# A change to a kernel

A Trainium2 kernel in Tile. Each change is traced through the code before it is run; then its result is given, and at the end why.

## The inputs

From the reference program:

~~~python
D_MODEL = 1024
BATCH = 1
SEQ = 1024
DEPTH = 2
N_A_LAYERS = DEPTH // 2
N_B_LAYERS = DEPTH - N_A_LAYERS
DN_HEADS = 8
DN_HEAD_DIM = D_MODEL // DN_HEADS
DN_WIDTH = DN_HEADS * DN_HEAD_DIM
CONV_K = 4
DN_CHUNK = 64
DA_HEADS = 8
DA_HEAD_DIM = D_MODEL // (2 * DA_HEADS)
DA_V_DIM = 2 * DA_HEAD_DIM
DA_QK_WIDTH = 2 * DA_HEADS * DA_HEAD_DIM
DA_WIDTH = DA_HEADS * DA_V_DIM
Q_BLOCK = 128
N_GROUPS = 4
EXPERTS_PER_GROUP = 8
N_EXPERTS = N_GROUPS * EXPERTS_PER_GROUP
TOP_K = 2
EXPERT_FF = D_MODEL // 2
MOE_BLOCK = 128
ALPHA = (2 * DEPTH) ** 0.25
BETA_INIT = (8 * DEPTH) ** -0.25
LN_EPS = 1e-5
RMS_EPS = 1e-6
kernel_name = 'yoco_deltanet_diffattn_hier_moe'
_drawn_inputs = setup_inputs
def setup_inputs(seed: int = 0) -> dict:
    key = jax.random.key(seed)
    ks = jax.random.split(key, 24)
    f32 = jnp.float32
    D = D_MODEL
    def nrm(k, shape, scale):
        return jax.random.normal(k, shape, f32) * scale
    in_a = 4 * DN_WIDTH + 2 * DN_HEADS
    x = nrm(ks[0], (BATCH, SEQ, D), 1.0)
    a_w_in = nrm(ks[1], (N_A_LAYERS, D, in_a), D ** -0.5)
    a_conv_w = nrm(ks[2], (N_A_LAYERS, CONV_K, 3 * DN_WIDTH), CONV_K ** -0.5)
    a_a_log = jnp.log(jax.random.uniform(ks[3], (N_A_LAYERS, DN_HEADS), f32, 1.0, 16.0))
    dt = jnp.exp(jax.random.uniform(ks[4], (N_A_LAYERS, DN_HEADS), f32, math.log(1e-3), math.log(1e-1)))
    a_dt_bias = dt + jnp.log(-jnp.expm1(-dt))
    a_norm_w = 1.0 + nrm(ks[5], (N_A_LAYERS, DN_HEAD_DIM), 0.02)
    a_w_out = nrm(ks[6], (N_A_LAYERS, DN_WIDTH, D), DN_WIDTH ** -0.5 * BETA_INIT)
    kv_w = nrm(ks[7], (D, DA_QK_WIDTH + DA_WIDTH), D ** -0.5)
    b_w_q = nrm(ks[8], (N_B_LAYERS, D, DA_QK_WIDTH), D ** -0.5)
    b_lambda = nrm(ks[9], (N_B_LAYERS, 4, DA_HEAD_DIM), 0.1)
    b_subln_w = 1.0 + nrm(ks[10], (N_B_LAYERS, DA_V_DIM), 0.02)
    b_w_out = nrm(ks[11], (N_B_LAYERS, DA_WIDTH, D), DA_WIDTH ** -0.5 * BETA_INIT)
    ln_mix_g = 1.0 + nrm(ks[12], (DEPTH, D), 0.02)
    ln_mix_b = nrm(ks[13], (DEPTH, D), 0.02)
    ln_ffn_g = 1.0 + nrm(ks[14], (DEPTH, D), 0.02)
    ln_ffn_b = nrm(ks[15], (DEPTH, D), 0.02)
    moe_w_group = nrm(ks[16], (DEPTH, D, N_GROUPS), D ** -0.5)
    moe_w_expert = nrm(ks[17], (DEPTH, D, N_EXPERTS), D ** -0.5)
    moe_w13 = nrm(ks[18], (DEPTH, N_EXPERTS, D, 2 * EXPERT_FF), D ** -0.5)
    moe_w2 = nrm(ks[19], (DEPTH, N_EXPERTS, EXPERT_FF, D), EXPERT_FF ** -0.5 * BETA_INIT)
    return {'x': x, 'a_w_in': a_w_in, 'a_conv_w': a_conv_w, 'a_a_log': a_a_log, 'a_dt_bias': a_dt_bias,
            'a_norm_w': a_norm_w, 'a_w_out': a_w_out, 'kv_w': kv_w, 'b_w_q': b_w_q, 'b_lambda': b_lambda,
            'b_subln_w': b_subln_w, 'b_w_out': b_w_out, 'ln_mix_g': ln_mix_g, 'ln_mix_b': ln_mix_b,
            'ln_ffn_g': ln_ffn_g, 'ln_ffn_b': ln_ffn_b, 'moe_w_group': moe_w_group,
            'moe_w_expert': moe_w_expert, 'moe_w13': moe_w13, 'moe_w2': moe_w2}
def setup_inputs(seed=0):
    import zlib
    import numpy as np
    out = dict(_drawn_inputs(seed))
    spreads = {}
    factors = {'a_norm_w': 6.844, 'b_lambda': 8.0, 'b_subln_w': 7.778}
    for name, (base, spread) in spreads.items():
        noise = np.random.default_rng([zlib.crc32(name.encode()), seed]).standard_normal(out[name].shape)
        drawn = base * np.exp(spread * noise) if base else spread * noise
        out[name] = __import__('jax').numpy.asarray(drawn.astype(out[name].dtype))
    for name, factor in factors.items():
        out[name] = (out[name] * factor).astype(out[name].dtype)
    return out
~~~

## The kernel

This version passes the check below. Parts that the changes do not touch are left out, as marked.

~~~python
import math
from contextlib import ExitStack
import numpy as np
import concourse.bass as bass
import concourse.tile as tile
from concourse import mybir
F32 = mybir.dt.float32
F32R = mybir.dt.float32r
BF16 = mybir.dt.bfloat16
I32 = mybir.dt.int32
U32 = mybir.dt.uint32
AF = mybir.ActivationFunctionType
OP = mybir.AluOpType
AX = mybir.AxisListType
PSUM = bass.MemoryType.PSUM
P = 128
D = 1024
T = 1024
KT = 8
NT = 8
H = 8
NE = 32
FF = 512
ALPHA = 4.0 ** 0.25
LN_EPS = 1e-5
RMS_EPS = 1e-6
LAM_INIT = 0.8 - 0.6 * math.exp(-0.3)
NEG = -1e30
FB = (5, 6, 6, 6, 7, 7, 8, 3)
F1, F2, F3, F4, F5 = 1, 1, 2, 1, 1
LEVELS = (2, 4, 8, 16, 32, 64)
CONST_COLS = {}
# ... lines 33 to 66 left out
def row_bc(ap, n):
    return bass.AP(tensor=ap.tensor, offset=ap.offset, ap=[[0, P], [1, n]])
def setup(c):
    nc = c.nc
    cols = c.ins["consts"].shape[1]
    c.ct = c.cp.tile([P, cols], F32, name="ct")
# ... lines 73 to 77 left out
    c.cb = c.cp.tile([P, 2 * P + 2], BF16, name="cb")
# ... lines 79 to 82 left out
    c.lg8 = c.cp.tile([P, NT, 8], F32, name="lg8")
    nc.gpsimd.memset(c.lg8, -3e38)
    c.el = c.cp.tile([P, NT, NE], F32, name="el")
    c.gates = c.cp.tile([P, NT, 2], F32, name="gates")
    c.xidx = c.cp.tile([P, 256], I32, name="xidx")
    c.yidx = c.cp.tile([P, 256], I32, name="yidx")
    c.ovl = c.cp.tile([1, 2, 17], I32, name="ovl")
def split(c, h, l, src):
    c.nc.scalar.copy(h, src)
    c.nc.vector.tensor_tensor(l, src, h.bitcast(F32), OP.subtract)
def mm3(c, out, ah, al, bh, bl, first, last):
    mm = c.nc.tensor.matmul
    mm(out, ah, bh, start=first, stop=False)
    mm(out, ah, bl, start=False, stop=False)
    mm(out, al, bh, start=False, stop=last)
def layer_norm_tile(c, a, g, b, dst):
    nc = c.nc
    st = c.lnp.tile([P, 2, 6], F32, name="ln_st")
    for k in range(2):
        nc.vector.bn_stats(st[:, k, :], a[:, k * 512:(k + 1) * 512])
    mv = c.lnp.tile([P, 2], F32, name="ln_mv")
    nc.vector.bn_aggr(mv, st)
    sd = c.lnp.tile([P, 2], F32, name="ln_sd")
# ... lines 106 to 115 left out
def phase_a(c, h1_dram):
    nc, tc, ins = c.nc, c.tc, c.ins
    with ExitStack() as es:
        sp = es.enter_context(tc.tile_pool(name="a_small", bufs=1))
        xp = es.enter_context(tc.tile_pool(name="a_x", bufs=1))
        wk_es = es.enter_context(ExitStack())
        wp = wk_es.enter_context(tc.tile_pool(name="a_w", bufs=2))
        wk = wk_es.enter_context(tc.tile_pool(name="a_wk", bufs=1))
        ps = wk_es.enter_context(tc.tile_pool(name="a_ps", bufs=2, space=PSUM))
        cw = sp.tile([P, 24, 4], F32, name="cw")
        nc.scalar.dma_start(cw, ins["conv_w"])
        prm = sp.tile([P, 2, H], F32, name="prm")
        nc.scalar.dma_start(prm[:, 0], row_bc(ins["a_log"], H))
        nc.scalar.dma_start(prm[:, 1], row_bc(ins["dt_bias"], H))
        nw = sp.tile([P, 1], F32, name="nw")
        nc.scalar.dma_start(nw, ins["norm_w"])
        wb = sp.tile([P, KT, 16], F32, name="wb")
        nc.scalar.dma_start(wb, ins["w_ba"])
        wbh = sp.tile([P, KT, 16], F32R, name="wbh")
        wbl = sp.tile([P, KT, 16], F32R, name="wbl")
        split(c, wbh, wbl, wb)
        xh, xl = [], []
        for k in range(KT):
            raw = c.raw.tile([P, T], F32, tag="raw", name="raw")
            nc.sync.dma_start(raw, ins["xT"][k * P:(k + 1) * P])
            h = xp.tile([P, T], F32R, tag=f"xh{k}", name=f"xh{k}")
            l = xp.tile([P, T], F32R, tag=f"xl{k}", name=f"xl{k}")
# ... lines 143 to 146 left out
        def decay_setup():
            bT = wk.tile([16, T], F32, tag="s", name="bT", bufs=5)
            for half in range(2):
                sl = slice(half * 512, (half + 1) * 512)
                pb = ps.tile([16, 512], F32, tag="iv", name="pb")
                for k in range(KT):
                    mm3(c, pb, wbh[:, k], wbl[:, k], xh[k][:, sl], xl[k][:, sl], k == 0, k == KT - 1)
                nc.scalar.copy(bT[:, sl], pb)
            pb = ps.tile([P, NT, 16], F32, tag="iv", name="pb")
            for t in range(NT):
                nc.tensor.transpose(pb[:, t], bT[:, t * P:(t + 1) * P], c.ident[:16, :16])
            y = sp.tile([P, NT, 2, H], F32, name="y")
            pbv = pb.rearrange("p t (a h) -> p t a h", a=2)
            nc.vector.tensor_scalar(y[:, :, 0], pbv[:, :, 0], -1.0, None, op0=OP.mult)
            nc.vector.tensor_tensor(y[:, :, 1], pbv[:, :, 1], prm[:, None, 1, :].to_broadcast([P, NT, H]), OP.add)
            e = scratch("e", shape=(P, NT, 2, H))
            nc.vector.scalar_tensor_tensor(e, y, -1.0, y, op0=OP.mult, op1=OP.max)
            nc.scalar.activation(e, e, AF.Exp, scale=-1.0)
            nc.vector.tensor_scalar(y, y, 0.0, None, op0=OP.max)
            z = scratch("z", shape=(P, NT, 2, H))
            nc.vector.tensor_scalar(z, e, 2.0, None, op0=OP.add)
            nc.vector.reciprocal(z, z)
            nc.vector.tensor_tensor(z, z, e, OP.mult)
            nc.vector.tensor_tensor(e, z, z, OP.mult)
            acc = scratch("acc", shape=(P, NT, 2, H))
            nc.vector.tensor_scalar(acc, e, 2.0 / 17.0, 2.0 / 15.0, op0=OP.mult, op1=OP.add)
            for m in (13.0, 11.0, 9.0, 7.0, 5.0, 3.0, 1.0):
                nc.vector.tensor_tensor(acc, acc, e, OP.mult)
                nc.vector.tensor_scalar(acc, acc, 2.0 / m, None, op0=OP.add)
            nc.vector.tensor_tensor(acc, acc, z, OP.mult)
            nc.vector.tensor_tensor(y, y, acc, OP.add)
            nc.scalar.activation(prm[:, 0], prm[:, 0], AF.Exp)
            g = sp.tile([P, NT, H], F32, name="g")
            nc.vector.scalar_tensor_tensor(g, y[:, :, 1], -1.0, prm[:, None, 0, :].to_broadcast([P, NT, H]),
                                           op0=OP.mult, op1=OP.mult)
            beta = sp.tile([P, NT, H], F32, name="beta")
            nc.scalar.activation(beta, y[:, :, 0], AF.Exp, scale=-1.0)
            pg = ps.tile([P, 2, NT * H], F32, tag="iv", name="pg")
            gf = g.rearrange("p t h -> p (t h)")
            nc.tensor.matmul(pg[:, 0], c.tri, gf, start=True, stop=True)
            nc.tensor.matmul(pg[:, 1], c.ones, gf, start=True, stop=True)
            gc = sp.tile([P, NT, H], F32, name="gc")
            nc.vector.tensor_copy(gc.rearrange("p t h -> p (t h)"), pg[:, 0])
            glast = sp.tile([P, NT, H], F32, name="glast")
            nc.scalar.activation(glast.rearrange("p t h -> p (t h)"), pg[:, 1], AF.Exp)
            a1 = sp.tile([P, NT, H], F32, name="a1")
            nc.vector.tensor_tensor(a1, gc, y[:, :, 0], OP.subtract)
            a2 = sp.tile([P, NT, H], F32, name="a2")
            nc.vector.tensor_tensor(a2.rearrange("p t h -> p (t h)"), pg[:, 1], gc.rearrange("p t h -> p (t h)"),
                                    OP.subtract)
            dk.update(beta=beta, glast=glast, gc=gc, a1=a1, a2=a2)
        def scratch(name, dt=F32, shape=(P, T)):
            return wk.tile(list(shape), dt, tag="s", name=name, bufs=5)
        pieces = [(n, hd) for hd in range(H) for n in ("k", "q", "z", "v")]
        base = {"q": 0, "k": 8, "v": 16, "z": 24}
        raws, whs, made = {}, {}, {}
        post = []
        def load_w(i):
            if i < len(pieces):
                n, hd = pieces[i]
                raw = c.raw.tile([P, KT, P], F32, tag="raw", name="raw")
                nc.sync.dma_start(raw, ins["w_in"][base[n] + hd])
                raws[i] = raw
        def split_w(i):
            if i < len(pieces):
                h = wp.tile([P, KT, P], F32R, name="wh")
                l = wp.tile([P, KT, P], F32R, name="wl")
                whs[i] = (h, l)
                split(c, h, l, raws.pop(i))
        def conv_post(idx, pr, dst, key):
            a = scratch("cv")
            nc.scalar.activation(a, pr[:, 1:1 + T], AF.Copy, scale=cw[:, idx, 0:1])
            yield
            for j in range(1, 4):
                for s in (0, 512):
                    nc.vector.scalar_tensor_tensor(a[:, s:s + 512], pr[:, 1 + j + s:513 + j + s], cw[:, idx, j:j + 1],
                                                   a[:, s:s + 512], op0=OP.mult, op1=OP.add)
                    yield
            nc.scalar.activation(dst, a.rearrange("p (t i) -> p t i", i=P), AF.Silu)
            n, hd = key
            if n in ("k", "q"):
                kq = made["kq", hd]
                m = 0 if n == "k" else 1
                if n == "k":
                    made["sm", hd] = wk.tile([P, 8, NT], F32, name="sm", bufs=2)
                sm = made["sm", hd]
                lnr = sm[:, 0:2]
                rowG, rowA, colb, ekb, ekd, kdb = (sm[:, i] for i in range(2, 8))
                sq = scratch("sq")
                nc.scalar.activation(sq.rearrange("p (t i) -> p t i", i=P), kq[:, :, m, :], AF.Square)
                yield
                pn = ps.tile([P, NT], F32, tag="sc", name="pn")
                for t in range(NT):
                    nc.tensor.matmul(pn[:, t:t + 1], sq[:, t * P:(t + 1) * P], c.ones[:, 0:1], start=True, stop=True)
                    if t % 3 == 2:
                        yield
                yield
                nc.scalar.activation(lnr[:, m], pn, AF.Ln, bias=c.rms_eps, scale=1.0)
                yield
                nc.vector.tensor_scalar(lnr[:, m], lnr[:, m], -0.5, None, op0=OP.mult)
                if n == "k":
                    nc.vector.tensor_tensor(rowG, lnr[:, 0], dk["a1"][:, :, hd], OP.add)
                    nc.vector.tensor_tensor(colb, lnr[:, 0], dk["gc"][:, :, hd], OP.subtract)
                    nc.vector.tensor_tensor(kdb, lnr[:, 0], dk["a2"][:, :, hd], OP.add)
                    yield
                    nc.scalar.activation(ekb, rowG, AF.Exp)
                    nc.scalar.activation(ekd, kdb, AF.Exp)
                else:
                    nc.vector.scalar_tensor_tensor(rowA, lnr[:, 1], -0.5 * math.log(128.0), dk["gc"][:, :, hd],
                                                   op0=OP.add, op1=OP.add)
            done.add(key)
            yield
        def run_post():
            while post:
                try:
                    next(post[0])
                    return
                except StopIteration:
                    post.pop(0)
        def proj_stream():
            for i in range(3):
                load_w(i)
            split_w(0)
            for i, (n, hd) in enumerate(pieces):
                while i >= limit[0]:
                    run_post()
                    yield
                load_w(i + 3)
                h, l = whs.pop(i)
                idx = base[n] + hd
                if n == "z":
                    zT = wk.tile([P, T], F32, name="zT", bufs=2)
                    made["z", hd] = zT
                else:
                    pr = wk.tile([P, T + 4], F32, name="pr", bufs=2)
                    nc.gpsimd.memset(pr[:, 0:4], 0.0)
                    if n == "k":
                        made["kq", hd] = wk.tile([P, NT, 2, P], F32, name="kq", bufs=2)
                    if n == "v":
                        made["v", hd] = wk.tile([P, NT, P], F32, name="vT")
                    dst = made["v", hd] if n == "v" else made["kq", hd][:, :, 0 if n == "k" else 1, :]
                for half in range(2):
                    pj = ps.tile([P, 512], F32, name="pj")
                    s = slice(half * 512, (half + 1) * 512)
                    for k in range(KT):
                        mm3(c, pj, h[:, k], l[:, k], xh[k][:, s], xl[k][:, s], k == 0, k == KT - 1)
                        if half == 0 and k == 3:
                            split_w(i + 1)
                        if k < KT - 1:
                            run_post()
                            yield
                    if n == "z":
                        nc.scalar.activation(zT[:, s], pj, AF.Silu)
                    else:
                        nc.scalar.copy(pr[:, 4 + half * 512:4 + (half + 1) * 512], pj)
                    if half == 1 and n != "z":
                        post.append(conv_post(idx, pr, dst, (n, hd)))
                    yield
        done = set()
        limit = [0]
        def delta_stream():
            for hd in range(H):
                yield from delta(hd)
        def delta(hd):
            kq = made.pop(("kq", hd))
            sm = made.pop(("sm", hd))
            rowG, rowA, colb, ekb, ekd, kdb = (sm[:, i] for i in range(2, 8))
            G = wk.tile([P, NT, P], F32, name="G")
            at = wk.tile([P, NT, P], F32, name="at")
            qd = wk.tile([P, NT, P], F32, name="qd")
            exs = []
            for gr in range(2):
                sl = slice(gr * 4, gr * 4 + 4)
                ex = scratch("ex", shape=(P, 4, 2, P))
                er = scratch("er", shape=(P, 4, P))
                for m, row, msk in ((0, rowG, c.mst), (1, rowA, c.min)):
                    pt = ps.tile([P, 4, P], F32, name="tr")
# ... lines 324 to 336 left out
            for gr in range(2):
                for i in range(0, 4, 2):
                    pk = ps.tile([P, 2, 2, P], F32, tag="iv", name="pk")
# ... lines 340 to 346 left out
            U = wk.tile([P, NT, P], F32, name="U")
            Tm = wk.tile([P, NT, P], F32, name="Tm")
# ... lines 349 to 352 left out
            kb = wk.tile([P, NT, P], F32, name="kb")
            kd = wk.tile([P, NT, P], F32, name="kd")
            for gr in range(2):
                sl = slice(gr * 4, gr * 4 + 4)
                pt = ps.tile([P, 4, P], F32, name="tr")
# ... lines 358 to 364 left out
            vb = wk.tile([P, NT, P], F32, name="vb")
            vT = made.pop(("v", hd))
            for gr in range(2):
                sl = slice(gr * 4, gr * 4 + 4)
                pt = ps.tile([P, 4, P], F32, name="tr")
# ... lines 370 to 373 left out
            def flip(dst, src, gr):
                pt = ps.tile([P, 4, P], F32, name="tr")
                for i in range(4):
                    nc.tensor.transpose(pt[:, i], src[:, gr * 4 + i, :], c.ident)
                nc.scalar.copy(dst[:, gr * 4:gr * 4 + 4], pt)
# ... lines 379 to 382 left out
            for s in LEVELS:
                tv = Tm.rearrange("p n (b w s) -> p n b w s", w=2, s=s)
                msk = getattr(c, f"m{s}")[:, None, :].to_broadcast([P, 4, 64])
                X = wk.tile([P, NT, 64], F32, name="X")
                for gr in range(2):
                    px = ps.tile([P, 4, 64], F32, tag="iv", name="px")
# ... lines 389 to 393 left out
                for gr in range(2):
                    px = ps.tile([P, 4, 64], F32, tag="iv", name="px")
# ... lines 396 to 404 left out
            wT = wk.tile([P, NT, P], F32, name="wT")
            for gr in range(2):
                pt = ps.tile([P, 4, P], F32, name="tr")
# ... lines 408 to 413 left out
            S = None
            pv = ps.tile([P, 4, P], F32, name="sc")
            nc.tensor.matmul(pv[:, 0], U[:, 0], vb[:, 0], start=True, stop=True)
            for t in range(NT):
                vn = wk.tile([P, P], F32, name="vn", bufs=2)
                nc.vector.tensor_copy(vn, pv[:, 0])
                yield F4
                if t < NT - 1:
                    nc.tensor.matmul(pv[:, 2], kd[:, t], vn, start=True, stop=True)
                    Sn = wk.tile([P, P], F32, name="S", bufs=2)
# ... lines 424 to 432 left out
                S = Sn
                if t < NT - 1:
                    pv = ps.tile([P, 4, P], F32, name="sc")
# ... lines 436 to 443 left out
            for half in range(2):
                s = slice(half * 512, (half + 1) * 512)
                pr2 = ps.tile([P, 512], F32, tag="iv", name="pr2")
                nc.tensor.matmul(pr2, c.ones, sq[:, s], start=True, stop=True)
                nc.scalar.activation(rs[:, s], pr2, AF.Ln, bias=c.rms_eps, scale=1.0 / P)
            nc.scalar.activation(rs, rs, AF.Exp, scale=-0.5)
            zT = made.pop(("z", hd))
            nc.vector.scalar_tensor_tensor(zT, oT, nw, zT, op0=OP.mult, op1=OP.mult)
            on = scratch("on")
            nc.vector.tensor_tensor(on, zT, rs, OP.mult)
            nc.scalar.dma_start(c.oT_dram[hd], on)
            yield 0
        def w_tiles(k):
            return (xp.tile([P, D], F32R, tag=f"xh{k}", name=f"wh{k}"), xp.tile([P, D], F32R, tag=f"xl{k}", name=f"wl{k}"))
# ... lines 458 to 460 left out
        def fill(n):
            for _ in range(n):
                if alive[0] and next(ps_, "end") == "end":
                    alive[0] = False
                if not alive[0]:
                    run_post()
                    if not post:
                        next(wout, None)
        limit[0] = 4
# ... lines 470 to 472 left out
        for hd in range(H):
            limit[0] = 4 * hd + 4
            while not {("k", hd), ("q", hd)} <= done:
                fill(1)
            limit[0] = 4 * hd + 10
            for n in delta(hd):
                fill(n)
        while next(wout, "end") != "end":
            pass
        wk_es.close()
        out_proj(c, ins["x"], 0, h1_dram)
def load_w_out(c, w_out, tiles):
    wh, wl = [], []
    for k in range(KT):
        raw = c.raw.tile([P, D], F32, tag="raw", name="raw")
# ... lines 488 to 497 left out
def out_proj(c, res, layer, h_dram):
    nc, tc, ins = c.nc, c.tc, c.ins
    with ExitStack() as es:
        xp = es.enter_context(tc.tile_pool(name="o_x", bufs=1))
        lp = es.enter_context(tc.tile_pool(name="o_l", bufs=2))
        nc.scalar.preload_act_table_set("natural_log_exp_and_others")
        c.lnp = lp
        ps = es.enter_context(tc.tile_pool(name="o_ps", bufs=3, space=PSUM))
        wr = xp.tile([P, KT, 36], F32, name="wr")
        nc.scalar.dma_start(wr, ins["w_route"][layer])
        lg = xp.tile([P, D], F32, name="lg")
        lb = xp.tile([P, D], F32, name="lb")
# ... lines 510 to 513 left out
        for k in range(KT):
            raw = c.raw.tile([P, D], F32, tag="raw", name="raw")
            nc.sync.dma_start(raw, c.oT_dram[k])
            h = xp.tile([P, D], F32R, name=f"oh{k}")
            l = xp.tile([P, D], F32R, name=f"ol{k}")
# ... lines 519 to 521 left out
        def mix(pt, t, k):
            s = slice(t * P, (t + 1) * P)
            for half in range(2):
                f = slice(half * 512, (half + 1) * 512)
                mm3(c, pt[:, half], oh[k][:, s], ol[k][:, s], wh[k][:, f], wl[k][:, f], k == 0, k == KT - 1)
        def logits(t, r):
            hT = lp.tile([P, KT, P], F32, name="hT")
            for gr in range(2):
                pt = ps.tile([P, 4, P], F32, name="ptr", bufs=1)
# ... lines 531 to 534 left out
            pl = ps.tile([P, 36], F32, name="pl", bufs=1)
# ... lines 536 to 539 left out
        first = [ps.tile([P, 2, 512], F32, name="po") for _ in range(2)]
# ... lines 541 to 544 left out
        for t in range(NT):
            r = lp.tile([P, D], F32, name="res", bufs=3)
            nc.sync.dma_start(r, res[t * P:(t + 1) * P])
            a = lp.tile([P, D], F32, name="acc")
            if t < 2:
                pt = first[t]
            else:
                pt = ps.tile([P, 2, 512], F32, name="po")
# ... lines 553 to 568 left out
def phase_b_attention(c, hT, hp):
    nc, tc, ins = c.nc, c.tc, c.ins
    SC = 64.0 ** -0.5
    nc.scalar.preload_act_table_set("natural_log_exp_and_others")
    with ExitStack() as es:
        sp = es.enter_context(tc.tile_pool(name="b_s", bufs=1))
        wp = es.enter_context(tc.tile_pool(name="b_w", bufs=2))
        wk = es.enter_context(tc.tile_pool(name="b_k", bufs=1))
        ps = es.enter_context(tc.tile_pool(name="b_ps", bufs=2, space=PSUM))
        idr = sp.tile([P, P], F32R, name="idr")
        nc.vector.tensor_copy(idr, c.ident)
        cmr = sp.tile([P, P], F32R, name="cmr")
        nc.vector.tensor_copy(cmr, c.cmask)
        sw = sp.tile([P, P], F32, name="sw")
        nc.scalar.dma_start(sw, row_bc(ins["subln_w"], P))
        nc.vector.tensor_scalar(sw, sw, 1.0 - LAM_INIT, None, op0=OP.mult)
        lp = sp.tile([P, 4, 64], F32, name="lp")
        nc.scalar.dma_start(lp.rearrange("p a b -> p (a b)"), row_bc(ins["lam"], 256))
        lm = sp.tile([P, 4], F32, name="lm")
# ... lines 588 to 590 left out
        nc.scalar.activation(lm[:, 0:2], lm[:, 0:2], AF.Exp)
        nc.vector.tensor_tensor(lm[:, 2:3], lm[:, 1:2], lm[:, 0:1], OP.subtract)
        nlam = lm[:, 3:4]
        nc.vector.tensor_scalar(nlam, lm[:, 2:3], -LAM_INIT, None, op0=OP.add)
        pieces = [(n, hd) for hd in range(H) for n in ("k", "q", "v")]
        base = {"k": 0, "v": 8, "q": 16}
        raws, whs, made, done = {}, {}, {}, set()
        post = []
        limit = [0]
        def load_w(i):
            if i < len(pieces):
                n, hd = pieces[i]
                raw = c.raw.tile([P, KT, P], F32, tag="raw", name="raw")
                nc.sync.dma_start(raw, ins["w_kvq"][base[n] + hd])
                raws[i] = raw
        def split_w(i):
            if i < len(pieces):
                h = wp.tile([P, KT, P], F32R, name="wh")
                l = wp.tile([P, KT, P], F32R, name="wl")
                whs[i] = (h, l)
                split(c, h, l, raws.pop(i))
        def run_post():
            while post:
                try:
                    next(post[0])
                    return
                except StopIteration:
                    post.pop(0)
        def stack_k(pj, s, hd):
            for m in range(2):
                src = pj[m * 64:(m + 1) * 64]
                hh, ll = made["k", hd][m]
                r = slice(m * 64, (m + 1) * 64)
                o = slice(64 - m * 64, 128 - m * 64)
                nc.scalar.copy(hh[r, s], src)
                nc.vector.tensor_tensor(ll[r, s], src, hh[r, s].bitcast(F32), OP.subtract)
                yield
                nc.scalar.copy(hh[o, s], src)
                nc.vector.tensor_tensor(ll[o, s], src, hh[r, s].bitcast(F32), OP.subtract)
                yield
        def stack_q(pj, s, hd):
            for m in range(2):
                src = pj[m * 64:(m + 1) * 64]
                q = made["q", hd][m]
                th = wk.tile([P, 512], F32R, name="qth", bufs=1)
# ... lines 636 to 643 left out
        def turn_v(vT, hd):
            vh, vl = made["v", hd]
            for gr in range(2):
                pt = ps.tile([P, 4, P], F32, tag="tr", name="vtr")
                for i in range(4):
                    nc.tensor.transpose(pt[:, i], vT[:, (gr * 4 + i) * P:(gr * 4 + i + 1) * P], c.ident)
                sl = slice(gr * 4, gr * 4 + 4)
                nc.scalar.copy(vh[:, sl], pt)
                nc.vector.tensor_tensor(vl[:, sl], pt, vh[:, sl].bitcast(F32), OP.subtract)
                yield
        def finish(key):
            done.add(key)
            yield
        def proj_stream():
            for i in range(3):
                load_w(i)
            split_w(0)
            for i, (n, hd) in enumerate(pieces):
                while i >= limit[0]:
                    run_post()
                    yield
                load_w(i + 3)
                h, l = whs.pop(i)
                if n == "k":
                    made["k", hd] = [(wk.tile([P, T], F32R, name=f"khh{m}", bufs=2),
                                      wk.tile([P, T], F32R, name=f"kll{m}", bufs=2)) for m in range(2)]
                elif n == "q":
                    made["q", hd] = [wk.tile([P, T], F32R, name=f"qs{m}", bufs=2) for m in range(2)]
                else:
                    made["v", hd] = (wk.tile([P, NT, P], F32R, name="vh", bufs=2),
                                     wk.tile([P, NT, P], F32R, name="vl", bufs=2))
                    vT = wk.tile([P, T], F32, name="vT")
                for half in range(2):
                    pj = ps.tile([P, 512], F32, name="pj")
                    s = slice(half * 512, (half + 1) * 512)
                    for k in range(KT):
                        mm3(c, pj, h[:, k], l[:, k], hT[0][:, k, s], hT[1][:, k, s], k == 0, k == KT - 1)
                        if half == 0 and k == 3:
                            split_w(i + 1)
                        if k < KT - 1:
                            run_post()
                            yield
                    if n == "k":
                        post.append(stack_k(pj, s, hd))
                    elif n == "q":
                        post.append(stack_q(pj, s, hd))
                    else:
                        nc.scalar.copy(vT[:, s], pj)
                        if half:
                            post.append(turn_v(vT, hd))
                    if half:
                        post.append(finish((n, hd)))
                    run_post()
                    yield
        def scores(hd, qi):
            L = (qi + 1) * P
            st = []
            for m in range(2):
                sc = ps.tile([P, T], F32, name="sc")
                q = made["q", hd][m][:, qi * P:(qi + 1) * P]
                hh, ll = made["k", hd][m]
                for s in range(0, L, 512):
                    w = min(512, L - s)
                    nc.tensor.matmul(sc[:, s:s + w], q, hh[:, s:s + w], start=True, stop=False)
                    nc.tensor.matmul(sc[:, s:s + w], q, ll[:, s:s + w], start=False, stop=(s + w < L))
                nc.tensor.matmul(sc[:, L - P:L], idr, cmr, start=False, stop=True)
                st.append(sc)
            return st
        def sm_max(st, qi):
            L = (qi + 1) * P
            sm = wk.tile([P, 12], F32, name="sm", bufs=4)
            es_ = []
            for m in range(2):
                nc.vector.tensor_reduce(sm[:, m:m + 1], st[m][:, 0:L], AX.X, OP.max)
                nc.vector.tensor_scalar(sm[:, 2 + m:3 + m], sm[:, m:m + 1], -SC, None, op0=OP.mult)
                e = wk.tile([P, T], F32, name="e", bufs=3)
                nc.scalar.activation(e[:, 0:L], st[m][:, 0:L], AF.Exp, bias=sm[:, 2 + m:3 + m], scale=SC,
                                     accum_out=sm[:, 4 + m:5 + m])
                es_.append(e)
            return es_, sm
        def sm_mix(es_, sm, qi):
            L = (qi + 1) * P
            nc.vector.reciprocal(sm[:, 6:8], sm[:, 4:6])
            nc.vector.tensor_scalar(sm[:, 8:9], sm[:, 7:8], sm[:, 4:5], nlam, op0=OP.mult, op1=OP.mult)
            nc.vector.scalar_tensor_tensor(es_[0][:, 0:L], es_[1][:, 0:L], sm[:, 8:9], es_[0][:, 0:L],
                                           op0=OP.mult, op1=OP.add)
            return es_[0]
        def turn_a(a, gr, n):
            pt = ps.tile([P, 4, P], F32, tag="tr", name="atr")
            for i in range(n):
                nc.tensor.transpose(pt[:, i], a[:, (gr * 4 + i) * P:(gr * 4 + i + 1) * P], c.ident)
            ah = wk.tile([P, 4, P], F32R, name="ah", bufs=2)
            al = wk.tile([P, 4, P], F32R, name="al", bufs=2)
            nc.scalar.copy(ah[:, 0:n], pt[:, 0:n])
            nc.vector.tensor_tensor(al[:, 0:n], pt[:, 0:n], ah[:, 0:n].bitcast(F32), OP.subtract)
            return ah, al
        def turn_o(o, oT, qi):
            pt = ps.tile([P, P], F32, tag="tr", name="otr")
            nc.tensor.transpose(pt, o, c.ident)
            nc.scalar.copy(oT[:, qi * P:(qi + 1) * P], pt)
        steps = [(hd, qi) for hd in range(H) for qi in range(NT)]
        def attention():
            st = scores(*steps[0])
            es_, sm = sm_max(st, 0)
            yield 3
            a = sm_mix(es_, sm, 0)
            yield 3
            oT, last = None, None
            for j, (hd, qi) in enumerate(steps):
                if qi == 0:
                    if last is not None:
                        last_hd, last_oT = hd - 1, oT
                    oT = wk.tile([P, T], F32, name="oT")
                ng = qi // 4 + 1
                aa = [turn_a(a, gr, min(4, qi + 1 - gr * 4)) for gr in range(ng)]
                nxt = steps[j + 1] if j + 1 < len(steps) else None
                if nxt:
                    need(nxt)
                    st = scores(*nxt)
                    es_, sm2 = sm_max(st, nxt[1])
                    a = sm_mix(es_, sm2, nxt[1])
                else:
                    yield 2
                if last is not None:
                    turn_o(*last)
                    if qi == 0:
                        nc.sync.dma_start(c.oT_dram[hd - 1], last[1])
                if not nxt or qi == 0:
                    yield 1
                vh, vl = made["v", hd]
                po = ps.tile([P, P], F32, tag="tr", name="po")
                for kt in range(qi + 1):
                    ah, al = aa[kt // 4]
                    mm3(c, po, ah[:, kt % 4], al[:, kt % 4], vh[:, kt], vl[:, kt], kt == 0, kt == qi)
                o = wk.tile([P, P], F32, name="o", bufs=2)
                nc.scalar.activation(o, po, AF.Square, scale=sm[:, 6:7], accum_out=sm[:, 9:10])
                nc.scalar.activation(sm[:, 9:10], sm[:, 9:10], AF.Ln, bias=c.rms_eps, scale=1.0 / P)
                nc.scalar.activation(sm[:, 9:10], sm[:, 9:10], AF.Exp, scale=-0.5)
                nc.vector.tensor_tensor(sm[:, 9:10], sm[:, 9:10], sm[:, 6:7], OP.mult)
                nc.vector.scalar_tensor_tensor(o, po, sm[:, 9:10], sw, op0=OP.mult, op1=OP.mult)
                last = (o, oT, qi)
                if nxt:
                    sm = sm2
                yield FB[qi]
            yield 2
            turn_o(*last)
            nc.sync.dma_start(c.oT_dram[H - 1], last[1])
            yield 0
        def w_tiles(k):
            if k == 0:
                wt.extend(hp.tile([P, KT, D], F32R, tag=f"hT{i}", name=f"wo{i}") for i in range(2))
            return wt[0][:, k], wt[1][:, k]
# ... lines 796 to 799 left out
        def fill(n):
            for _ in range(n):
                if alive[0] and next(pst, "end") == "end":
                    alive[0] = False
                if not alive[0]:
                    run_post()
                    if not post:
                        next(wout, None)
        def need(step):
            hd, qi = step
            if qi == 0:
                limit[0] = max(limit[0], 3 * hd + 3)
                while not {("k", hd), ("q", hd), ("v", hd)} <= done:
                    fill(1)
            limit[0] = max(limit[0], 3 * hd + 3 + (3 if qi >= 1 else 0))
        need((0, 0))
        for n in attention():
            fill(n)
        while next(wout, "end") != "end":
            pass
def routing(c):
    nc, tc = c.nc, c.tc
    with ExitStack() as es:
        sp = es.enter_context(tc.tile_pool(name="r_s", bufs=1))
        wp = es.enter_context(tc.tile_pool(name="r_w", bufs=3))
        ps = es.enter_context(tc.tile_pool(name="r_ps", bufs=1, space=PSUM))
        def f(shape, name, dt=F32):
            return sp.tile([P] + list(shape), dt, name=name)
        def bc(ap, n):
            return ap[:, :, None].to_broadcast([P, NT, n])
# ... lines 830 to 862 left out
        M = f([NT + 1, NE], "M", BF16)
# ... lines 864 to 868 left out
        pp = ps.tile([P, NT, NE], F32, name="pp")
# ... lines 870 to 883 left out
        pt = ps.tile([P, 256], F32, name="pt")
        tokv = c.tokv.rearrange("p (t k) -> p t k", k=2)
        n = 0
        for t in range(NT):
            for k in range(2):
                l = wp.tile([P, P], F32R, name="l")
                nc.vector.tensor_scalar(l, c.io256[:, 0:P], qf[:, k, t:t + 1], None, op0=OP.is_equal)
                r = wp.tile([P, 256], F32R, name="r")
# ... lines 892 to 896 left out
        nc.vector.tensor_scalar(zt, pt, 0.0, c.padv, op0=OP.is_equal, op1=OP.mult)
        nc.vector.scalar_tensor_tensor(c.yidx, pt, -1.0, zt, op0=OP.add, op1=OP.add)
        nc.vector.tensor_scalar(c.xidx, c.yidx, 1, None, op0=OP.logical_shift_right)
        pc = ps.tile([P, 4], F32, name="pc")
# ... lines 901 to 912 left out
        po = ps.tile([1, 17], F32, name="po")
# ... lines 914 to 923 left out
def experts(c, layer, h_dram, y_dram):
# ... lines 925 to 927 left out
    with ExitStack() as es:
        rp = es.enter_context(tc.tile_pool(name="m_raw", bufs=8))
        wp = es.enter_context(tc.tile_pool(name="m_w", bufs=10))
        xp = es.enter_context(tc.tile_pool(name="m_x", bufs=2))
        ps = es.enter_context(tc.tile_pool(name="m_ps", bufs=1, space=PSUM))
        X0 = [xp.tile([P, D], F32, name=f"X{i}", bufs=1) for i in range(3)]
# ... lines 934 to 937 left out
        def load(e, i):
            raw = rp.tile([P, D], F32, name="mraw")
            if i < KT:
                src = w13[bass.ds(e.id, 1), i * P:(i + 1) * P]
            else:
                src = w2[bass.ds(e.id, 1), (i - KT) * P:(i - KT + 1) * P]
            nc.sync.dma_start(raw, src.rearrange("a p f -> (a p) f"))
            e.raw[i] = raw
        def cut(e, i):
            h = wp.tile([P, D], F32R, name="mh")
            l = wp.tile([P, D], F32R, name="ml")
            split(c, h, l, e.raw.pop(i))
            e.w[i] = (h, l)
        def new(eid, xcol, ycol, slot):
            e = E()
            e.id, e.xcol, e.ycol, e.raw, e.w = eid, xcol, ycol, {}, {}
            e.X = X0[slot % 3]
            return e
        def gather(e):
            nc.gpsimd.indirect_dma_start(out=e.X, out_offset=None, in_=h_dram,
                                         in_offset=bass.IndirectOffsetOnAxis(ap=e.xcol, axis=0),
                                         bounds_check=T - 1, oob_is_err=False)
        def tr_x(e, gr):
            if gr == 0:
                e.xh = xp.tile([P, KT, P], F32R, name="xTh")
                e.xl = xp.tile([P, KT, P], F32R, name="xTl")
            pt = ps.tile([P, 4, P], F32, name="mtr", bufs=2)
            for i in range(4):
                k = gr * 4 + i
                nc.tensor.transpose(pt[:, i], e.X[:, k * P:(k + 1) * P], c.ident)
            sl = slice(gr * 4, gr * 4 + 4)
            nc.scalar.copy(e.xh[:, sl], pt)
            nc.vector.tensor_tensor(e.xl[:, sl], pt, e.xh[:, sl].bitcast(F32), OP.subtract)
        def m1(e, k):
            if k == 0:
                e.hc = ps.tile([P, 2, 512], F32, name="hc", bufs=2)
            h, l = e.w.pop(k)
            for half in range(2):
                f = slice(half * 512, (half + 1) * 512)
                mm3(c, e.hc[:, half], e.xh[:, k], e.xl[:, k], h[:, f], l[:, f], k == 0, k == KT - 1)
        def act(e):
            s = xp.tile([P, FF], F32, name="sil")
            nc.scalar.activation(s, e.hc[:, 0], AF.Silu)
            e.hid = xp.tile([P, FF], F32, name="hid")
            nc.vector.tensor_tensor(e.hid, s, e.hc[:, 1], OP.mult)
        def tr_h(e):
            e.hh = xp.tile([P, 4, P], F32R, name="hTh")
            e.hl = xp.tile([P, 4, P], F32R, name="hTl")
            pt = ps.tile([P, 4, P], F32, name="mtr", bufs=2)
            for k in range(4):
                nc.tensor.transpose(pt[:, k], e.hid[:, k * P:(k + 1) * P], c.ident)
            nc.scalar.copy(e.hh, pt)
            nc.vector.tensor_tensor(e.hl, pt, e.hh.bitcast(F32), OP.subtract)
        def m2(e, k):
            if k == 0:
                e.py = ps.tile([P, 2, 512], F32, name="py")
            h, l = e.w.pop(KT + k)
            for half in range(2):
                f = slice(half * 512, (half + 1) * 512)
                mm3(c, e.py[:, half], e.hh[:, k], e.hl[:, k], h[:, f], l[:, f], k == 0, k == 3)
        def out(e):
            y = xp.tile([P, 2, 512], F32, name="ysb")
            nc.scalar.copy(y[:, 0], e.py[:, 0])
            nc.vector.tensor_copy(y[:, 1], e.py[:, 1])
            nc.gpsimd.indirect_dma_start(out=y_dram, out_offset=bass.IndirectOffsetOnAxis(ap=e.ycol, axis=0),
                                         in_=y.rearrange("p a f -> p (a f)"), in_offset=None,
                                         bounds_check=2 * T - 1, oob_is_err=False)
        AHEAD, CUT = 6, 2
# ... lines 1006 to 1008 left out
        def advance(what, fn, upto):
            while pos[what] < min(upto, len(seq)):
                fn(*seq[pos[what]])
                pos[what] += 1
# ... lines 1013 to 1019 left out
        def tick():
            nonlocal step
            step += 1
            advance("cut", cut, step + CUT)
            advance("load", load, step + CUT + AHEAD)
# ... lines 1025 to 1053 left out
        if c.overflow:
            trips = nc.values_load(c.ovl[:, 0, 16:17], min_val=0, max_val=16, skip_runtime_bounds_check_because=why)
            with tc.For_i(0, trips, 1) as it:
                eid = nc.sync.value_load(c.ovl[0:1, 1, bass.ds(it, 1)], min_val=0, max_val=NE - 1)
                col = nc.vector.value_load(c.ovl[0:1, 0, bass.ds(it, 1)], min_val=0, max_val=255)
                xc = xp.tile([P, 1], I32, name="xc", bufs=1)
                yc = xp.tile([P, 1], I32, name="yc", bufs=1)
# ... lines 1061 to 1079 left out
def combine(c, layer, h_dram, y_dram, dst, hT=None):
    nc, tc, ins = c.nc, c.tc, c.ins
    with ExitStack() as es:
        xp = es.enter_context(tc.tile_pool(name="c_x", bufs=1))
        lp = es.enter_context(tc.tile_pool(name="c_l", bufs=3))
        ps = es.enter_context(tc.tile_pool(name="c_ps", bufs=2, space=PSUM))
        c.lnp = lp
        lg = xp.tile([P, D], F32, name="lg")
        lb = xp.tile([P, D], F32, name="lb")
# ... lines 1089 to 1091 left out
        for t in range(NT):
            a = lp.tile([P, D], F32, name="acc")
            nc.scalar.dma_start(a, h_dram[t * P:(t + 1) * P])
            y = lp.tile([P, 2, D], F32, name="yin")
# ... lines 1096 to 1099 left out
            r = lp.tile([P, D], F32, name="res")
            layer_norm_tile(c, a, lg, lb, r)
            nc.scalar.dma_start(dst[t * P:(t + 1) * P], r)
            if hT is not None:
                for gr in range(2):
                    pt = ps.tile([P, 4, P], F32, name="ctr")
# ... lines 1106 to 1133 left out
def build(c, out):
    nc, tc = c.nc, c.tc
    with ExitStack() as es:
        es.enter_context(tc.manual_schedule())
        c.cp = es.enter_context(tc.tile_pool(name="c", bufs=1))
        dr = es.enter_context(tc.tile_pool(name="dr", bufs=1, space=bass.MemoryType.DRAM))
        c.oT_dram = dr.tile([H, P, T], F32, name="oT_dram")
        h1 = dr.tile([T, D], F32, name="h1")
        h2 = dr.tile([T, D], F32, name="h2")
        h3 = dr.tile([T, D], F32, name="h3")
        y1 = dr.tile([2 * T, D], F32, name="y1")
        y2 = dr.tile([2 * T, D], F32, name="y2")
        setup(c)
        with tc.tile_pool(name="raw", bufs=4) as c.raw:
# ... lines 1148 to 1150 left out
        with tc.tile_pool(name="raw", bufs=4) as c.raw:
            with tc.tile_pool(name="hT", bufs=1) as hp:
                hT = [hp.tile([P, KT, T], F32R, tag=f"hT{i}", name=f"hT{i}") for i in range(2)]
# ... lines 1154 to 1159 left out
def kernel(**inputs):
# ... lines 1161 to 1167 left out
    c.ins = {k: nc.dram_tensor("in_" + k, a.shape, mybir.dt.from_np(a.dtype), kind="ExternalInput").ap()
             for k, a in arrays.items()}
    out = nc.dram_tensor("out", (T, D), F32, kind="ExternalOutput").ap()
# ... lines 1171 to 1175 left out
~~~

## The check

Each version is built for the chip and then run in the instruction-level simulator with its race detector on. The run must end, and the outputs must be finite and agree with the reference within bounds. A version can fail by a data race, a semaphore race, a deadlock, NaN or inf, wrong values, a read of memory that it has not written, or a refusal by the build. The simulator fills memory that was never written with NaN and refuses most reads of bytes that still belong to an earlier tile. Tile gives a tile its slot at its first write; tiles of one tag take their slots in the order in which the code first writes them, while other ready work may be reordered; a deadlock over slots is found when the kernel is built. The race detector takes semaphore waits and drains, with what follows from them, as order. Queue order serves between TensorE's matmuls and transposes, except in the row-tile case below; on another engine it does not order a compute instruction's write after an earlier compute instruction's read, whatever the distance. It also counts as data races, when nothing orders them, two engines on one PSUM bank and 32-partition quadrant, reads included; two matmuls from different row tiles of one tiling mode into one bank and quadrant; and two Pool instructions in which different Q7 cores both read or both write the same 16 partitions, the cores being counted from each operand's start partition. A wait on an engine's compute instruction covers its earlier compute instructions. Most reads of SBUF or PSUM bytes last written under another tensor's name are refused, padding included.

## Change 1, to the kernel above

~~~diff
--- before.py
+++ after.py
@@ -26,6 +26,7 @@
 RMS_EPS = 1e-6
 LAM_INIT = 0.8 - 0.6 * math.exp(-0.3)
 NEG = -1e30
+QUIET = 2
 FB = (5, 6, 6, 6, 7, 7, 8, 3)
 F1, F2, F3, F4, F5 = 1, 1, 2, 1, 1
 LEVELS = (2, 4, 8, 16, 32, 64)
@@ -90,6 +91,11 @@
 def split(c, h, l, src):
     c.nc.scalar.copy(h, src)
     c.nc.vector.tensor_tensor(l, src, h.bitcast(F32), OP.subtract)
+def split_pool(c, h, l, src):
+    n = h.shape[1] // 2
+    for s in (slice(0, n), slice(n, 2 * n)):
+        c.nc.scalar.copy(h[:, s], src[:, s])
+        c.nc.gpsimd.tensor_tensor(l[:, s], src[:, s], h[:, s].bitcast(F32), OP.subtract)
 def mm3(c, out, ah, al, bh, bl, first, last):
     mm = c.nc.tensor.matmul
     mm(out, ah, bh, start=first, stop=False)
@@ -212,7 +218,7 @@
                 h = wp.tile([P, KT, P], F32R, name="wh")
                 l = wp.tile([P, KT, P], F32R, name="wl")
                 whs[i] = (h, l)
-                split(c, h, l, raws.pop(i))
+                split_pool(c, h, l, raws.pop(i))
         def conv_post(idx, pr, dst, key):
             a = scratch("cv")
             nc.scalar.activation(a, pr[:, 1:1 + T], AF.Copy, scale=cw[:, idx, 0:1])
@@ -257,7 +263,7 @@
             done.add(key)
             yield
         def run_post():
-            while post:
+            while post and not quiet[0]:
                 try:
                     next(post[0])
                     return
@@ -304,6 +310,7 @@
                     yield
         done = set()
         limit = [0]
+        quiet = [False]
         def delta_stream():
             for hd in range(H):
                 yield from delta(hd)
@@ -459,13 +466,15 @@
         ps_ = proj_stream()
         alive = [True]
         def fill(n):
-            for _ in range(n):
+            for j in range(n):
+                quiet[0] = n > 2 and j >= n - QUIET
                 if alive[0] and next(ps_, "end") == "end":
                     alive[0] = False
                 if not alive[0]:
                     run_post()
-                    if not post:
+                    if not post and not quiet[0]:
                         next(wout, None)
+            quiet[0] = False
         limit[0] = 4
         fill(8)
         decay_setup()
@@ -597,6 +606,7 @@
         raws, whs, made, done = {}, {}, {}, set()
         post = []
         limit = [0]
+        quiet = [False]
         def load_w(i):
             if i < len(pieces):
                 n, hd = pieces[i]
@@ -608,9 +618,9 @@
                 h = wp.tile([P, KT, P], F32R, name="wh")
                 l = wp.tile([P, KT, P], F32R, name="wl")
                 whs[i] = (h, l)
-                split(c, h, l, raws.pop(i))
+                split_pool(c, h, l, raws.pop(i))
         def run_post():
-            while post:
+            while post and not quiet[0]:
                 try:
                     next(post[0])
                     return
@@ -737,10 +747,12 @@
             nc.scalar.copy(ah[:, 0:n], pt[:, 0:n])
             nc.vector.tensor_tensor(al[:, 0:n], pt[:, 0:n], ah[:, 0:n].bitcast(F32), OP.subtract)
             return ah, al
-        def turn_o(o, oT, qi):
+        def turn_o(o, oT, hd, qi):
             pt = ps.tile([P, P], F32, tag="tr", name="otr")
             nc.tensor.transpose(pt, o, c.ident)
-            nc.scalar.copy(oT[:, qi * P:(qi + 1) * P], pt)
+            nc.scalar.copy(oT[:, qi % 4], pt)
+            if qi % 4 == 3:
+                nc.sync.dma_start(c.oT_dram[hd][:, (qi - 3) * P:(qi + 1) * P], oT.rearrange("p a b -> p (a b)"))
         steps = [(hd, qi) for hd in range(H) for qi in range(NT)]
         def attention():
             st = scores(*steps[0])
@@ -750,10 +762,8 @@
             yield 3
             oT, last = None, None
             for j, (hd, qi) in enumerate(steps):
-                if qi == 0:
-                    if last is not None:
-                        last_hd, last_oT = hd - 1, oT
-                    oT = wk.tile([P, T], F32, name="oT")
+                if qi % 4 == 0:
+                    oT = wk.tile([P, 4, P], F32, name="oT", bufs=2)
                 ng = qi // 4 + 1
                 aa = [turn_a(a, gr, min(4, qi + 1 - gr * 4)) for gr in range(ng)]
                 nxt = steps[j + 1] if j + 1 < len(steps) else None
@@ -764,10 +774,6 @@
                     a = sm_mix(es_, sm2, nxt[1])
                 else:
                     yield 2
-                if last is not None:
-                    turn_o(*last)
-                    if qi == 0:
-                        nc.sync.dma_start(c.oT_dram[hd - 1], last[1])
                 if not nxt or qi == 0:
                     yield 1
                 vh, vl = made["v", hd]
@@ -781,13 +787,15 @@
                 nc.scalar.activation(sm[:, 9:10], sm[:, 9:10], AF.Exp, scale=-0.5)
                 nc.vector.tensor_tensor(sm[:, 9:10], sm[:, 9:10], sm[:, 6:7], OP.mult)
                 nc.vector.scalar_tensor_tensor(o, po, sm[:, 9:10], sw, op0=OP.mult, op1=OP.mult)
-                last = (o, oT, qi)
+                yield FB[qi] // 2
+                if last is not None:
+                    turn_o(*last)
+                last = (o, oT, hd, qi)
                 if nxt:
                     sm = sm2
-                yield FB[qi]
+                yield FB[qi] - FB[qi] // 2
             yield 2
             turn_o(*last)
-            nc.sync.dma_start(c.oT_dram[H - 1], last[1])
             yield 0
         def w_tiles(k):
             if k == 0:
@@ -798,13 +806,15 @@
         pst = proj_stream()
         alive = [True]
         def fill(n):
-            for _ in range(n):
+            for j in range(n):
+                quiet[0] = n > 2 and j >= n - QUIET
                 if alive[0] and next(pst, "end") == "end":
                     alive[0] = False
                 if not alive[0]:
                     run_post()
-                    if not post:
+                    if not post and not quiet[0]:
                         next(wout, None)
+            quiet[0] = False
         def need(step):
             hd, qi = step
             if qi == 0:
~~~

### Trace

1. Hunks, in order.
- `QUIET = 2`: a constant.
- `split_pool`: two halves of dim 1. ACT copies `h`, Pool subtracts into `l`, all in SBUF.
- `split_w` in phase A and in attention now calls it; pool tags `wh`, `wl`, `raw`.
- `run_post` in both phases does nothing while `quiet[0]` is set.
- Both `fill` functions set `quiet[0]` for the last two ticks when `n > 2`. This moves the instructions of posts, which read PSUM tag `pj` (bufs=2).
- `turn_o`: `oT` becomes `[P, 4, P]`, bufs=2, with one DMA per four blocks into `oT_dram[hd]`.
- `attention`: `turn_o` moves after the output step, between `yield FB[qi] // 2` and the rest; the old DMAs go.

2. Is `split_pool` legal and complete? `h.shape[1]` is KT = 8, so `n = 4` and the slices are 0:4 and 4:8, which cover the tile. The operands are `raw`, `h`, `l`, all SBUF on 128 partitions; the Trainium skill's PSUM page bars GpSimd only from PSUM. Both Pool instructions start at partition 0, so core k serves the same 16 partitions in each, and they touch disjoint columns. `l` is F32R written from Pool rather than Vector; the Trainium skill does not say that this is refused. No fault is shown.

3. Could quiet in phase A leave `vT` unwritten before `delta` pops it? The printed lines of `delta` show no wait for `("v", hd)`. The printed values `F1, F2, F3, F4, F5 = 1, 1, 2, 1, 1` are at most 2, and `n > 2` fails for them. `fill(8)` is quiet for j = 6, 7, but `post` is empty until piece 0 ends at tick 16. Lines 470-472 and parts of `delta` are left out. On the printed values nothing moves in this phase.

4. `oT` and `o`. `oT` is created at qi = 0 and 4. The tuple `last` carries the older tile, so block 3 goes into its own tile at step qi = 4, before block 4 is turned at step 5. At `qi % 4 == 3` all four blocks are written, and columns `(qi-3)*P:(qi+1)*P` are 0:512 or 512:1024. The final `turn_o(*last)` has hd 7, qi 7 and sends the last half. For `o` with bufs=2: `o` of step j is written while j-1 is unturned, then j-1 is turned in step j, before j+1 needs its slot. Bytes: 4*128 floats twice equals T floats twice, against one T before, 4 KiB more per partition; the total cannot be formed from the printed lines. `tr` has `po` read by `scalar_tensor_tensor(o, po, ...)` before the `otr` tile. These places are sound.

5. Does quiet in attention delay the reads of `pj`? Ticks for one head from the yields, E for an effective `run_post`, Q for quiet:
- qi 0: yields 1, 2, 3 give ticks 1E 2E 3E 4E 5Q 6Q.
- qi 1: yields 3, 3 give 7E 8Q 9Q 10E 11Q 12Q.
- qi 2: yields 3, 3 give 13E 14Q 15Q 16E 17Q 18Q.
- qi 3: 19E 20Q 21Q 22E 23Q 24Q.

At qi 0, `need(nxt)` for (0,1) raises `limit` to 6 before tick 1, and the generator is parked at piece 3, the `k` of head 1. So tick 1 issues its first matmuls.

6. Position of the projection. A half takes eight ticks: seven in `if k < KT - 1`, and one at the end. The `k` piece's half 0 (tile A of `pj`) ends at tick 8, where `post.append(stack_k(pj, s, hd))` is followed by a quiet `run_post`. Half 1 (tile B) runs ticks 9 to 16. Piece `q` half 0 (tile C) begins at tick 17.

7. How far is `stack_k(A)` by then? It has four segments, each with a read of `src = pj[...]`, one per effective call. Tick 10 runs segment 1, tick 13 segment 2, tick 16 segment 3. Ticks 17 and 18 are quiet. Segment 4, `nc.scalar.copy(hh[o, s], src)` and the subtract from `src`, comes at tick 19. Before the change it was finished by tick 11, since ticks 8, 9, 10, 11 all called it.

8. Does C need A's slot? `pj = ps.tile([P, 512], F32, name="pj")` has bufs=2, and A and B hold both slots. B's posts have not begun. C's first write is the matmul at tick 17, and A is released only after all its accessors, segment 4 included. So C's matmul waits for instructions written two ticks later.

9. Can segment 4 still be reached? Between tick 18 and tick 19 the attention step qi = 3 is issued. `turn_a` puts `nc.tensor.transpose(pt[:, i], ...)` on TensorE behind C's matmuls, then `nc.scalar.copy(ah[:, 0:n], pt[:, 0:n])` on ACT. `sm_max` and `sm_mix` also wait for new scores from TensorE. Segment 4's `nc.scalar.copy` is behind all of them on ACT. The Trainium skill's TensorE page has matmuls start in program order and calls ACT strict FIFO. In code order the cycle closes: C's matmul waits for segment 4 on ACT, that waits behind the `ah` copy, and that waits for a transpose behind C's matmul.

10. Could a reordering free it? Segment 4 is ready in data once A and segment 3 are done, so a scheduler free to hoist it would do so. `build` enters `tc.manual_schedule()`, which points to issue in the written order; its working is not printed. Under that order the cycle is certain for head 0.

11. Remaining places. `need` uses `fill(1)`, never quiet, so its loop ends with `done` filled, `v` included, since the keys come from `finish`. The last head has no pieces left, and `post` is empty then. `wout` is drained after attention as before.

12. Weighing. No data race or uninitialised read shows: the moved readers still follow their writers. The one fault is the `pj` slot: a third tile is written before the first tile's last read, with attention work on TensorE and ACT wedged between. It is expected as a deadlock over slots, found at build. The doubt is whether the scheduler may hoist the post; a Pool write of F32R is a smaller doubt.

Verdict before the run: it deadlocks (chance of passing: 17 in 100).

### Result

The version deadlocked.

~~~text
DeadlockException: Deadlock detected!
Tile pj_14367 (needed by I-14368, InstMatmult from kernel.py::101) is waiting for a slot of tag 'pj' (without tag= or offset=, a tile's tag is its name) of pool 'b_ps' (bufs=2); all of that tag's slots are held by pj_14201, pj_14282.
If the tiles on a line above must be live at the same time, raise bufs= for their tag or give some of them another tag.
  line 1181, in kernel: with tile.TileContext(nc) as c.tc:
~~~

## Trying a fix

Steps 7 to 9 found it: pj_14367 is tile C, and pj_14201 and pj_14282 are A and B, both slots of `b_ps`. A repair is to write every post reading A before C's first matmul, quiet or not. Both projection halves need this.

~~~diff
--- before.py
+++ after.py
@@ -620,6 +620,6 @@
                 whs[i] = (h, l)
                 split_pool(c, h, l, raws.pop(i))
-        def run_post():
-            while post and not quiet[0]:
+        def run_post(force=False):
+            while post and (force or not quiet[0]):
                 try:
                     next(post[0])
@@ -685,4 +685,6 @@
                     vT = wk.tile([P, T], F32, name="vT")
                 for half in range(2):
+                    while len(post) > 2 - half:
+                        run_post(True)
                     pj = ps.tile([P, 512], F32, name="pj")
                     s = slice(half * 512, (half + 1) * 512)
~~~

Before half 0 the newest half owns the last two posts, before half 1 at most the last one. Draining down to `2 - half` therefore leaves at most one unread `pj` tile, and the forced call cannot spin while quiet. Slots and memory do not grow. The drained posts read only matmuls already written. The remaining risk is a fault hidden behind the deadlock, such as Pool writing F32R, or the left-out lines of `stack_q`; both seem smaller than the evidence for the cure. Chance of passing: 85 in 100.

The patched version passed the check.

The run confirms that the slot fault of `b_ps` is gone and that no second fault hid behind it; the patched version was not run on a chip. The patch cures it and gives up only the quiet on forced posts. The forecast's "The drained posts read only matmuls already written" is too wide: `turn_v` reads `vT` and writes its own transposes. Phase A was left unpatched and passes.

## Why change 1 failed

The rule behind the message: a tile needs a free slot of its tag, and a slot is not free while a read of the older tile is still to run; the build deadlocks when, as in the written order here, that read stands behind work that waits for the new tile.

What protected these lines before the change was the call of `run_post` on every tick. The four segments of `stack_k` were written at ticks 8 to 11, well before the tile that reuses the slot was first written at tick 17.

On a chip. The build stops while the instructions are being ordered, so no program exists and nothing reaches a chip.

The trace in hindsight. The trace's verdict was right. Steps 5 to 9 decided it, and their tick counts hold on recount.

Step 4 is false: "4*128 floats twice equals T floats twice, against one T before, 4 KiB more per partition". 4*128 is 512 floats, so two tiles hold 1024 floats, T once, 4 KiB in all: the same as the single `oT` before, with no growth. Step 1 is too wide where it says of both phases that the posts read `pj`: in phase A `conv_post` reads `pr`, and in attention `turn_v` reads `vT`. Step 9 is too wide where it puts segment 4 behind `sm_mix` on ACT: `sm_mix` writes only Vector instructions. The `ah` copy, which closes the cycle it names, is on ACT.

Step 10 rested on `tc.manual_schedule()`, whose working is not printed; the refused build settles that no reordering freed the slot here. Step 3 rested partly on left-out lines of `delta`; the patched version passes with phase A unchanged. The doubt over a Pool write of F32R is settled as far as the check goes, since the patched version keeps `split_pool`.

To carry over. When a change delays or skips deferred work that reads a rotating PSUM tile, count the effective calls up to the tile that reuses the slot, and check that the old tile's last reader is written before that tile's first write.
